# A change to a kernel

A Trainium2 kernel in raw Bass. Each change is traced through the code before it is run; then its result is given, and at the end why.

## The inputs

From the reference program:

~~~python
D_MODEL = 1024
BATCH = 1
SEQ = 256
DEPTH = 2
N_MIXERS = 2
N_HGRN_LAYERS = (DEPTH + 1) // 2
N_DSA_LAYERS = DEPTH // 2
HGRN_EXPAND = 128
HGRN_HEADS = D_MODEL // HGRN_EXPAND
HGRN_DK = HGRN_EXPAND
HGRN_DV = D_MODEL // HGRN_HEADS
HGRN_CHUNK = 32
ATT_HEADS = 16
ATT_HEAD_DIM = D_MODEL // ATT_HEADS
ATT_KV_HEADS = 2
ATT_GROUP = ATT_HEADS // ATT_KV_HEADS
IDX_HEADS = 8
IDX_HEAD_DIM = 64
TOPK_MAX = 256
Q_BLOCK = 128
DSA_SPLITS = (ATT_HEADS * ATT_HEAD_DIM, ATT_KV_HEADS * ATT_HEAD_DIM, ATT_KV_HEADS * ATT_HEAD_DIM,
              IDX_HEADS * IDX_HEAD_DIM, IDX_HEAD_DIM, IDX_HEADS)
DSA_IN_WIDTH = sum(DSA_SPLITS)
REL_BUCKETS = 32
REL_MAX_DIST = 128
D_FF = 2816
CONV_WIDTH = 3
EPS = 1e-6
NEG_BIG = -1e30
TINY = 1e-30
N_EVEN = (DEPTH + 1) // 2
N_ODD = DEPTH // 2
N_NORMS = 6
D_FF_2 = ((8 * D_MODEL // 3 + 127) // 128) * 128
FFN_RES = 0.5
SB_HEADS = 8
SB_HEAD_DIM = 64
SB_WIDTH = SB_HEADS * SB_HEAD_DIM
SB_BLOCK = 128
CONV_CH = D_MODEL // 2
def setup_inputs(seed=0):
    out = dict(first_inputs(seed))
    for name, value in second_inputs(seed + 1).items():
        if name != "x":
            out[name + "_2"] = value
    return out
def setup_inputs(seed=0):
    import zlib
    import numpy as np
    out = dict(_drawn_inputs(seed))
    spreads = {}
    factors = {'gla_b_gate_2': 8.0}
    for name, (base, spread) in spreads.items():
        noise = np.random.default_rng([zlib.crc32(name.encode()), seed]).standard_normal(out[name].shape)
        drawn = base * np.exp(spread * noise) if base else spread * noise
        out[name] = __import__('jax').numpy.asarray(drawn.astype(out[name].dtype))
    for name, factor in factors.items():
        out[name] = (out[name] * factor).astype(out[name].dtype)
    return out
~~~

## The kernel

This version passes the check below. Parts that the changes do not touch are left out, as marked.

~~~python
from contextlib import ExitStack
import math
import numpy as np
import concourse.bass as bass
from concourse import mybir
F32 = mybir.dt.float32
F32R = mybir.dt.float32r
BF16 = mybir.dt.bfloat16
U8 = mybir.dt.uint8
ALU = mybir.AluOpType
ACT = mybir.ActivationFunctionType
AX_X = mybir.AxisListType.X
P = 128
D = 1024
SEQ = 256
NTB = SEQ // P
NK = D // P
# ... lines 18 to 20 left out
RING = 4
# ... lines 22 to 28 left out
ATT_HEADS = 16
# ... lines 30 to 34 left out
GLA_TAU = 16.0
BUCKETS = 32
# ... lines 37 to 42 stand in the diff
    c = np.zeros((P, CONST_COLS), np.float32)
    i = np.arange(P)
    row, col = i[:, None], i[None, :]
    c[:, IDENT:IDENT + P] = np.eye(P)
    c[:, CAUSAL:CAUSAL + P] = np.where(col > row, NEG_BIG, 0.0)
    c[:, STRICT:STRICT + P] = np.where(row >= col, NEG_BIG, 0.0)
# ... lines 49 to 65 left out
    def __call__(self, sem, more=1):
# ... lines 67 to 72 left out
    def take(self, slot, dmas=1):
# ... lines 74 to 80 left out
def build(nc, A, out):
    with ExitStack() as ctx:
        def sb(name, shape, dt=F32):
            return ctx.enter_context(nc.sbuf_tensor(name, shape, dt))
        def sem(name):
            return ctx.enter_context(nc.semaphore(name))
# ... lines 87 to 90 left out
        x_hi = sb("x_hi", [P, NK, SEQ], F32R)
        x_lo = sb("x_lo", [P, NK, SEQ], F32R)
        xn = sb("xn", [P, NTB, D])
        g_hi = sb("g_hi", [P, 2, SEQ], F32R)
        g_lo = sb("g_lo", [P, 2, SEQ], F32R)
        const = sb("const", [P, CONST_COLS])
# ... lines 97 to 102 stand in the diff
        ident = const[:, IDENT:IDENT + P]
        zeros = const[:, ZEROS:ZEROS + 512]
        ssq = small[:, 0:2]
        ms = small[:, 2:4]
        std = small[:, 4:6]
        rstd = small[:, 6:8]
        head_ssq = small[:, 8:24]
        head_ms = small[:, 24:40]
        head_std = small[:, 40:56]
        head_rstd = small[:, 56:72]
        lb = small[:, 72:80]
        one_minus_lb = small[:, 80:88]
# ... lines 115 to 119 left out
        ln_std = small[:, 144:146]
        ln_rstd = small[:, 146:148]
        def words(a, n):
            return arena[:, a:a + n]
        proj = words(0, 16 * 512).rearrange("p (s n) -> p s n", n=512)
        ff_c = words(0, 1024).rearrange("p (b g t) -> p b g t", b=2, g=2)
        ff_s = words(1024, 512).rearrange("p (b t) -> p b t", b=2)
        ff_g = words(1536, 512).rearrange("p (b t) -> p b t", b=2)
        gain_row = words(15360, 1024)
        bias_x = words(8192, 16 * 256).rearrange("p (h c) -> p h c", h=ATT_HEADS)
        row_of, row_src, n_rows = {}, [], 0
        for name, src in [
            ("attn_norm", A["attn_norm"].rearrange("l (c p) -> (l c) p", p=P)),
            ("ffn_norm", A["ffn_norm"].rearrange("l (c p) -> (l c) p", p=P)),
# ... lines 134 to 158 left out
        def col(name, i=0):
            c = row_of[name] + i
            return cols[:, c:c + 1]
# ... lines 162 to 168 left out
        lb_step = sem("lb_step")
        bias_vec_done, bias_vec_copied, bias_out, bias_in = (
            sem("bias_vec_done"), sem("bias_vec_copied"), sem("bias_out"), sem("bias_in"))
        gain_in, gate_in = sem("gain_in"), sem("gate_in")
        h_ready = sem("h_ready")
        rms_sq, rms_ms, rms_std = sem("rms_sq"), sem("rms_ms"), sem("rms_std")
        xn_ready, turned, x_hi_done, x_ready = sem("xn_ready"), sem("turned"), sem("x_hi_done"), sem("x_ready")
        proj_free = [sem(f"proj_free{s}") for s in range(RING)]
        up_half = sem("up_half")
        half_done = sem("half_done")
# ... lines 179 to 183 left out
        gt_hi = [sem(f"gt_hi{b}") for b in range(2)]
        g_ready = sem("g_ready")
        dve_step = sem("dve_step")
# ... lines 187 to 194 left out
        at_mask, at_bias, at_qk, at_max, at_exp, at_tr, at_pt, at_pv = (
            sem("at_mask"), sem("at_bias"), sem("at_qk"), sem("at_max"), sem("at_exp"), sem("at_tr"), sem("at_pt"), sem("at_pv"))
# ... lines 197 to 201 left out
        stored = sem("stored")
# ... lines 203 to 232 left out
        def dsa_views():
            return dict(
                q=words(0, 2048).rearrange("p (c t) -> p c t", t=SEQ), k=words(2048, 512).rearrange("p (c t) -> p c t", t=SEQ),
                qi=words(2560, 1024).rearrange("p (c t) -> p c t", t=SEQ), ki=words(3584, SEQ),
                v=words(3584 + SEQ, SEQ).rearrange("p (b n) -> p b n", b=NTB), w=words(4096, 16),
                w_scaled=words(4112, 16), att_min=words(4128, 32), att_sum=words(4160, 32), att_inv=words(4192, 32),
                relu=words(12288, 6 * 512).rearrange("p (b s) -> p b s", b=6),
# ... lines 240 to 246 stand in the diff
                k=words(1024, 1024).rearrange("p (c t) -> p c t", t=SEQ),
                u=words(2048, 1024).rearrange("p (c t) -> p c t", t=SEQ), gate=words(3072, 1024),
                v=proj[:, 8:10, :], pad=words(5120, 4 * (SEQ + CONV_TAPS - 1)).rearrange("p (c t) -> p c t", c=4),
                co=words(6400, 1024).rearrange("p (c t) -> p c t", t=SEQ), cs=words(7424, 1024).rearrange("p (c t) -> p c t", t=SEQ),
                l=words(9216, 768).rearrange("p (b n) -> p b n", b=2),
                sp=words(9984, 768).rearrange("p (b n) -> p b n", b=2), w=words(10752, 768).rearrange("p (b n) -> p b n", b=2))
# ... lines 253 to 259 left out
        def _(sp):
            ring = Uses()
            def load(slot, pieces):
                u, _ = ring.take(slot, len(pieces))
                sp.wait_ge(slab_ready[slot], u + 1)
                for dst, src in pieces:
                    sp.dma_start(dst, src).then_inc(raw_full[slot], 16)
            def load_four_columns(w, c0, n, stride=RING * SLAB):
                with sp.Fori(0, n) as i:
                    for s in range(RING):
                        sp.wait_ge(slab_ready[s], i + (ring.uses[s] + 1))
                        sp.dma_start(raw_cols(s), col_slab(w, i * stride + (c0 + s * SLAB))).then_inc(raw_full[s], 16)
# ... lines 272 to 276 left out
            def load_ffn(f):
# ... lines 278 to 280 left out
                with sp.Fori(0, NF - 1) as i:
                    sp.wait_ge(slab_ready[0], i + (ring.uses[0] + 1))
                    sp.dma_start(raw_cols(0), col_slab(up, i * SLAB + SLAB)).then_inc(raw_full[0], 16)
                    sp.wait_ge(slab_ready[1], i + (ring.uses[1] + 1))
                    sp.dma_start(raw_cols(1), col_slab(up, i * SLAB + (FF + SLAB))).then_inc(raw_full[1], 16)
                    sp.wait_ge(slab_ready[2], i + (ring.uses[2] + 1))
                    sp.dma_start(raw_rows(2), row_slab(down, i * SLAB)).then_inc(raw_full[2], 16)
# ... lines 288 to 310 left out
            load_ffn(4)
            load(2, [(raw_cols(2, 0, GATE_RANK), col_slab(gla_in, 12 * SLAB, GATE_RANK))])
# ... lines 313 to 321 stand in the diff
            def low(slot, u):
                pool.wait_ge(hi_done[slot], u + 1)
                pool.tensor_tensor(w_lo[slot][:, :], raw[slot][:, :], w_hi[slot][:, :].bitcast(F32), ALU.subtract)\
                    .then_inc(slab_ready[slot], 1)
            def low_one(slot):
                u, _ = ring.take(slot)
# ... lines 328 to 334 left out
            def low_ffn():
# ... lines 336 to 338 left out
                    for s in range(2):
                        low(s, i + ring.uses[s])
                for s in range(3):
                    ring.skip(s, NF - 1)
                low_one(3)
            low_four(3)
            pool.wait_ge(la_gate, 1)
            for hd in range(HG_HEADS):
                k = hgrn_views()["k"][:, hd * SEQ:hd * SEQ + SEQ]
                ins = pool.tensor_scalar(k, k, one_minus_lb[:, hd:hd + 1], None, ALU.mult)
# ... lines 349 to 354 left out
            dsa = dsa_views()
            for tb in range(NTB):
# ... lines 357 to 359 left out
                for g in range(0, ATT_HEADS, 4):
                    S = (tb + 1) * P
                    dst = bias_x[:, g:g + 4, :] if tb else dsa["bias_0"][:, g:g + 4, :]
                    pool.tensor_tensor(dst, bias_x[:, g:g + 4, SEQ - S:SEQ],
                                       dsa["mask"][:, tb, 0:S].unsqueeze(1).broadcast_to([P, 4, S]), ALU.add).then_inc(at_bias, 1)
# ... lines 365 to 378 left out
        def _(act):
            ring, want = Uses(), Tally()
# ... lines 381 to 383 left out
            def fetch(dst, src):
                nonlocal consts
                act.dma_start(dst, src).then_inc(const_in, 16)
                consts += 16
            def link(ins):
                ins.then_inc(act_step, 1)
                act.wait_ge(act_step, want(act_step))
            def high(slot, u, full):
                act.wait_ge(raw_full[slot], full)
                act.wait_ge(slab_used[slot], u + 1)
                act.activation(w_hi[slot][:, :], raw[slot][:, :], ACT.Copy).then_inc(hi_done[slot], 1)
# ... lines 395 to 404 left out
                    act.wait_ge(proj_free[s], made[s] + 1)
            def evacuate(s, dst, scale=1.0):
                act.wait_ge(slab_used[s], ring.uses[s] + 1)
                act.activation(dst, ps[:, 4 + s, :], ACT.Copy, scale=scale).then_inc(proj_free[s], 1)
                made[s] += 1
            def rms(src, ready):
                act.activation(small[:, 152:153], const[:, ZEROS:ZEROS + 1], ACT.Sqrt)
                for tb in range(NTB):
                    ready(tb)
                    act.activation(xn[:, tb, :], src(tb), ACT.Square, accum_out=ssq[:, tb:tb + 1]).then_inc(rms_sq, 1)
                    act.wait_ge(rms_ms, want(rms_ms))
                    act.activation(std[:, tb:tb + 1], ms[:, tb:tb + 1], ACT.Sqrt).then_inc(rms_std, 1)
            def rms_residual(updates):
                rms(lambda tb: h[:, tb, :], lambda tb: act.wait_ge(h_ready, 2 * updates - 1 + tb) if updates else None)
            def split_turned(gains):
                for c in range(NK):
                    if c % 2 == 0:
                        act.wait_ge(turned, want(turned))
                    act.activation(x_hi[:, c, :], ps[:, 4 + c // 2, c % 2 * SEQ:c % 2 * SEQ + SEQ], ACT.Copy,
                                   scale=gains[c]).then_inc(x_hi_done, 1)
            def norm(name, i, updates):
                rms_residual(updates)
                split_turned([col(name, i * NK + c) for c in range(NK)])
            def product_done(tb):
                if tb == 0:
                    act.wait_ge(half_done, products_done + 1)
                else:
                    act.wait_ge(slab_used[3], ring.uses[3] + 1)
            def rms_product():
                nonlocal products_done
                rms(lambda tb: ps[:, 2 * tb:2 * tb + 2, :].rearrange("p b n -> p (b n)"), product_done)
                products_done += 1
            def ffn(conv, f_conv, f):
                b0, b1, b2 = ring.uses[0], ring.uses[1], ring.uses[2]
                m0, m1, m2 = ring.dmas[0], ring.dmas[1], ring.dmas[2]
                q0 = f * NF
# ... lines 441 to 445 left out
                def start_gate(b, i):
                    up_done(b, i)
                    bank = ps[:, 4 + b, :]
                    if conv:
                        for g in range(2):
                            c = i * 2 + (row_of["ffn_conv_w"] + f_conv * 132 + 88 + g * 22 + b)
                            cb = i * 2 + (row_of["ffn_conv_b"] + f_conv * 44 + g * 22 + b)
                            ins = act.activation(ff_c[:, b, g, :], bank[:, g * SEQ:g * SEQ + SEQ], ACT.Identity,
                                                 bias=cols[:, bass.ds(cb, 1)], scale=cols[:, bass.ds(c, 1)])
                        ins.then_inc(conv_in[b], 1)
                    else:
                        act.activation(ff_s[:, b, :], bank[:, 0:SEQ], ACT.Silu).then_inc(silu_done[b], 1)
# ... lines 458 to 468 stand in the diff
                    else:
                        high(0, i + b0, i * 16 + (m0 + 16))
# ... lines 471 to 473 left out
                        conv_silu(0, i)
                    if not last:
# ... lines 476 to 483 stand in the diff
                    body(i, False)
                body(NF - 1, True)
# ... lines 486 to 496 left out
            act.activation(cols[:, 0:n_rows], ps[:, 0:2, :].rearrange("p b n -> p (b n)")[:, 0:n_rows], ACT.Copy).then_inc(cols_ready, 1)
            act.wait_ge(lb_step, 1)
            act.activation(lb_b, lb_a, ACT.Exp).then_inc(lb_step, 1)
# ... lines 500 to 506 left out
            def linear_attention(H, slabs):
                for n, m in enumerate(LEVELS + [P]):
                    for half in halves(la["e"], m):
                        act.wait_ge(la_diff, want(la_diff))
                        act.activation(half, half, ACT.Exp).then_inc(la_exp, 1)
# ... lines 512 to 517 left out
                for tb in range(NTB):
                    act.wait_ge(la_out, want(la_out))
# ... lines 520 to 522 left out
                    at = tb * H
# ... lines 524 to 531 left out
            for s in range(RING):
                evacuate(s, proj[:, 8 + s, :])
                high_one(s)
                if s == 0:
                    act.wait_ge(la_ln_in, 1)
                    act.activation(la["f"], la["f"], ACT.Ln)
                    act.activation(la["ln2"], la["ln2"], ACT.Ln, scale=1.0 / LN_EDGE).then_inc(la_ln, 1)
# ... lines 539 to 545 left out
            act.wait_ge(h_ready, 2 * 1)
# ... lines 547 to 556 left out
            dsa = dsa_views()
            def index_relu(bank):
                act.wait_ge(ix_dots, bank + 1)
                act.activation(dsa["relu"][:, bank, :], ps[:, bank % 4, :], ACT.Relu).then_inc(ix_relu, 1)
# ... lines 561 to 570 left out
            evacuate(0, words(2048, 512), -64 ** -0.5)
            UNITS = NTB * ATT_HEADS
# ... lines 573 to 591 stand in the diff
            high_one(0)
            high_one(1)
            norm("ffn_norm", 1, 3)
            ffn(True, 1, 1)
            def fetch_gain(src):
                act.dma_start(gain_row, src.unsqueeze(0).broadcast_to([P, D])).then_inc(gain_in, 16)
# ... lines 598 to 603 left out
            updates = 5
            for l in range(2):
                pre(l, 0, updates)
                act.wait_ge(h_ready, 2 * updates)
# ... lines 608 to 618 left out
                act.wait_ge(h_ready, 2 * updates)
                fetch_gain(A["norm_g_2"][l, 3])
                if l == 0:
# ... lines 622 to 655 left out
                    for c in range(4):
                        act.wait_ge(cv_back, c // 2 + 1)
                        act.activation(hyb["cs"][:, c, :], ps[:, 2 + c // 2, c % 2 * SEQ:c % 2 * SEQ + SEQ], ACT.Silu,
                                       bias=col("conv_ln_b_2", c), scale=col("conv_ln_g_2", c)).then_inc(cv_silu, 1)
# ... lines 660 to 685 left out
                act.wait_ge(h_ready, 2 * updates)
# ... lines 687 to 694 left out
        def _(dve):
            used, made, want = [0] * RING, [0] * RING, Tally()
# ... lines 697 to 699 left out
            def link(ins):
                ins.then_inc(dve_step, 1)
                dve.wait_ge(dve_step, want(dve_step))
            def flat(bank, n=1):
                return ps[:, bank:bank + n, :].rearrange("p b n -> p (b n)")
            def copy_product(s, at, parts=(P, 512), scale=1.0):
# ... lines 706 to 708 left out
                dst, src = arena[0:parts[0], at:at + parts[1]], ps[0:parts[0], 4 + s, 0:parts[1]]
                dve.tensor_scalar(dst, src, scale, None, ALU.mult).then_inc(proj_free[s], 1)
            def copy_products(n, at):
                for j in range(n):
                    copy_product(j % RING, at + j * 512)
            def copy_four(n, at):
                with dve.Fori(0, n) as i:
                    for s in range(RING):
                        dve.wait_ge(slab_used[s], i + (used[s] + 2))
                        dve.tensor_copy(arena[:, bass.ds(i * 2048 + (at + s * 512), 512)], ps[:, 4 + s, :]).then_inc(proj_free[s], 1)
                for s in range(RING):
                    used[s] += n
                    made[s] += n
            def inverse_rms(tb, half=False):
                one = slice(tb, tb + 1)
                dve.wait_ge(rms_sq, want(rms_sq))
                dve.tensor_scalar(ms[:, one], ssq[:, one], 1.0 / D, EPS, ALU.mult, ALU.add).then_inc(rms_ms, 1)
                dve.wait_ge(rms_std, want(rms_std))
                link(dve.reciprocal(rstd[:, one], std[:, one]))
                if half:
                    link(dve.tensor_scalar(rstd[:, one], rstd[:, one], 0.5, None, ALU.mult))
                return rstd[:, one]
            def split_turned(gains):
                for c in range(NK):
                    if c % 2 == 0:
# ... lines 734 to 760 stand in the diff
            def ffn(conv, f_conv, f):
                q0 = f * NF
                def body(i, last):
                    if conv:
                        for b in range(2):
                            bank = ps[:, 4 + b, :]
                            def tap(g, k):
                                shift = 2 - k
                                c = i * 2 + (row_of["ffn_conv_w"] + f_conv * 132 + k * 44 + g * 22 + b)
                                dst = ff_c[:, b, g, shift:SEQ]
# ... lines 771 to 778 left out
                    for b in range(2):
                        dve.wait_ge(silu_done[b], i + (q0 + 1))
                        if not conv and b == 0:
                            dve.wait_ge(g_ready, i * 2 + 2 * q0)
                        up = ff_c[:, b, 1, :] if conv else ps[:, 4 + b, SEQ:2 * SEQ]
# ... lines 784 to 790 stand in the diff
                        dve.tensor_tensor(w_lo[2][:, :], raw[2][:, :], w_hi[2][:, :].bitcast(F32), ALU.subtract)\
# ... lines 792 to 799 left out
            def linear_attention(la, H, dv, gains):
# ... lines 801 to 803 left out
                def differences(n):
# ... lines 805 to 808 left out
                    if n:
                        dve.wait_ge(la_factors, want(la_factors, 2))
                    for dst, x, y in ((e_lo, r, b_lo), (e_up, b_up, r)):
                        dve.tensor_tensor(dst, x, y, ALU.subtract).then_inc(la_diff, 1)
# ... lines 813 to 820 left out
                for n in range(banks):
                    dve.wait_ge(la_scores, want(la_scores))
# ... lines 823 to 825 left out
                for n, m in enumerate(levels):
                    for t, x, part in ((kt, k, 0), (qt, q, 1)):
                        dve.wait_ge(la_exp, want(la_exp))
                        dve.tensor_tensor(halves(t, m)[part], halves(x, m)[part], halves(e, m)[part], ALU.mult)\
                            .then_inc(la_factors, 1)
                    if n + 1 < len(levels):
# ... lines 832 to 835 left out
                        for bank in range(H // 4):
                            dve.wait_ge(la_scores, want(la_scores))
                            at = scores[:, bank * 1024:bank * 1024 + 1024]\
                                .rearrange("p (b n two m) -> p b n two m", b=8, two=2, m=m)[:, :, :, 1, :]
                            src = flat(2 * (n % 2) + bank).rearrange("p (b n m) -> p b n m", b=8, m=m)
# ... lines 841 to 863 left out
            def low_of_banks(n):
                for b in range(n):
                    dve.wait_ge(x_hi_done, want(x_hi_done))
# ... lines 867 to 878 left out
            dve.tensor_tensor(lb_a, lb_col, lb_col, ALU.subtract).then_inc(lb_step, 1)
# ... lines 880 to 894 left out
            link(ins)
# ... lines 896 to 898 left out
            dve.tensor_tensor(la["f"], la["f"], la["ln2"], ALU.add).then_inc(la_q, 1)
            dve.wait_ge(la_q, 1)
# ... lines 901 to 911 stand in the diff
            copy_product(2, 3072)
# ... lines 913 to 918 left out
            for tb in range(NTB):
                S = (tb + 1) * P
                score = dsa["score"][:, tb, 0:S]
                for hd in range(IDX_HEADS):
                    w = dsa["w_scaled"][:, tb * IDX_HEADS + hd:tb * IDX_HEADS + hd + 1]
                    bank, at = (2 * (1 + hd // 4) + hd % 2, hd // 2 % 2) if tb else (hd % 2, hd // 2)
                    dve.wait_ge(ix_relu, bank + 1)
                    r = dsa["relu"][:, bank, at * S:at * S + S]
                    if hd == 0:
                        dve.tensor_scalar(score, r, w, None, ALU.mult).then_inc(ix_acc, 1)
                    else:
                        dve.wait_ge(ix_acc, tb * IDX_HEADS + hd)
                        dve.scalar_tensor_tensor(score, r, w, score, ALU.mult, ALU.add).then_inc(ix_acc, 1)
            dve.wait_ge(ix_acc, NTB * IDX_HEADS)
            for tb in range(NTB):
                S = (tb + 1) * P
# ... lines 935 to 937 left out
                rest, src = dsa["rest"][:, 0:S], score
                for _ in range(TOP_K // 8):
                    link(dve.max(top8, src))
                    link(dve.match_replace(rest, top8, src, TAKEN))
                    src = rest
                mask = dsa["mask"][:, tb, 0:S]
                link(dve.tensor_scalar(mask, rest, TAKEN, -NEG_BIG, ALU.is_gt, ALU.mult))
                diag = dsa["mask"][:, tb, S - P:S]
                dve.tensor_tensor(diag, diag, const[:, CAUSAL:CAUSAL + P], ALU.subtract).then_inc(at_mask, 1)
            UNITS = NTB * ATT_HEADS
# ... lines 948 to 979 stand in the diff
            for tb in range(NTB):
                r = inverse_rms(tb)
                dve.scalar_tensor_tensor(h[:, tb, :], h[:, tb, :], r, gain_row, ALU.mult, ALU.mult)\
                    .then_inc(h_ready, 1)
            for l in range(2):
                norm("norm_g_2", l * 6)
# ... lines 986 to 988 left out
                if l == 0:
# ... lines 990 to 994 left out
                    dve.tensor_scalar(hyb["k_all"], hyb["k_all"], 64 ** -0.5, None, ALU.mult).then_inc(sb_k, 1)
# ... lines 996 to 1000 left out
                    def convolve(n):
                        for _ in range(n):
# ... lines 1003 to 1005 left out
                            src, dst, w = hyb["pad"][:, c, k:k + SEQ], hyb["co"][:, c, :], col("conv_dw_w_2", k * 4 + c)
                            if k == 0:
                                dve.tensor_scalar(dst, src, w, col("conv_dw_b_2", c), ALU.mult, ALU.add).then_inc(cv_tap, 1)
                            else:
                                dve.wait_ge(cv_tap, want(cv_tap))
                                dve.scalar_tensor_tensor(dst, src, w, dst, ALU.mult, ALU.add).then_inc(cv_tap, 1)
                    def stick_softplus(hd):
# ... lines 1013 to 1015 left out
                        dve.scalar_tensor_tensor(hyb["sp"][:, hd % 2, :], ps[:, hd % 4, 0:3 * P], 0.0, hyb["l"][:, hd % 2, :],
                                                 ALU.max, ALU.add).then_inc(sb_sp, 1)
# ... lines 1018 to 1065 left out
        def _(pe):
            used, made, want = [0] * RING, [0] * RING, Tally()
# ... lines 1068 to 1093 left out
            def project_four(how, n, fresh=None):
                with pe.Fori(0, n) as i:
                    for s in range(RING):
                        pe.wait_ge(slab_ready[s], i + (used[s] + 2))
                        pe.wait_ge(proj_free[s], i + (made[s] + 1))
                        (how(s) if s or fresh is None else how(s, fresh)).then_inc(slab_used[s], 1)
# ... lines 1100 to 1118 left out
                    pe.wait_ge(proj_free[s], made[s] + 1)
            def x_new():
# ... lines 1121 to 1132 stand in the diff
                for s in range(RING):
                    pe.wait_ge(slab_ready[s], used[s] + 2)
                    for tb in range(NTB):
# ... lines 1136 to 1142 left out
                        if s == RING - 1 and tb == 0:
                            ins.then_inc(half_done, 1)
                    ins.then_inc(slab_used[s], 1)
                    used[s] += 1
            def ffn(f):
# ... lines 1148 to 1161 left out
                def down(s, u, i, last):
                    pe.wait_ge(slab_ready[s], u + 2)
                    pe.wait_ge(g_ready, i * 2 + (2 * q0 + 2))
# ... lines 1165 to 1171 stand in the diff
                    ins.then_inc(slab_used[s], 1)
                up(0, 0)
# ... lines 1174 to 1181 left out
            def linear_attention(la, H, dv, between):
# ... lines 1183 to 1192 left out
                for n, m in enumerate(LEVELS):
                    between(n)
                    pe.wait_ge(la_factors, want(la_factors, 2))
# ... lines 1196 to 1199 left out
                def outputs(tb):
                    for hd in range(H):
# ... lines 1202 to 1204 left out
                        ins = pe.matmul(o, la["scores"][:, n * P:n * P + P], v_of(la, tb, hd, dv), start=True, stop=tb == 0,
                                        skip_group_check=True)
                        if tb == 1:
                            ins = pe.matmul(o, la["cross"][:, hd * P:hd * P + P], v_of(la, 0, hd, dv), start=False, stop=True,
                                            skip_group_check=True)
                    ins.then_inc(la_out, 1)
                pe.wait_ge(la_masked, want(la_masked, 1 + len(LEVELS)))
                all_copied()
                outputs(0)
                pe.wait_ge(la_factors, want(la_factors, 2))
# ... lines 1215 to 1217 left out
                pe.wait_ge(la_cross, want(la_cross))
# ... lines 1219 to 1221 left out
            for t in range(n_row_tiles):
                k = min(P, n_rows - t * P)
                ins = pe.transpose(ps[:, t // 4, t % 4 * P:t % 4 * P + k], rows[0:k, t, :], ident[0:k, 0:k])
# ... lines 1225 to 1230 stand in the diff
            la = hgrn_views()
# ... lines 1232 to 1241 stand in the diff
                features(s, 4 + s, 0, P, 0, fresh)
                return tokens(s, 4 + s, P, P, SEQ)
# ... lines 1244 to 1247 left out
            dsa = dsa_views()
            def index_dots(pair):
                tb = min(pair, 1)
                S = (tb + 1) * P
# ... lines 1252 to 1274 left out
            UNITS = NTB * ATT_HEADS
            def queries_keys(n):
# ... lines 1277 to 1285 stand in the diff
                tb = n // ATT_HEADS
                pe.wait_ge(at_exp, n + 1)
# ... lines 1288 to 1319 stand in the diff
                    project_four(feature_slab, 2, x_new())
                    project(token_slab, 0)
                    project(token_slab, 1)
                    pe.wait_ge(sb_k, 1)
                    def stick_logits(hd):
# ... lines 1325 to 1331 left out
                        for c0 in (0, SEQ):
                            ins = pe.matmul(bank[:, c0:c0 + P], ident, const[:, STRICT:STRICT + P], start=False, stop=False,
                                            skip_group_check=True)
# ... lines 1335 to 1365 left out
                    pe.wait_ge(cv_norm, NTB)
                    for c in range(4):
                        for tb in range(NTB):
                            at = c % 2 * SEQ + tb * P
# ... lines 1370 to 1373 left out
                else:
# ... lines 1375 to 1388 left out
                    pe.wait_ge(la_q, 2)
                    def values_and_gates(n):
# ... lines 1391 to 1399 stand in the diff
        "dsa_w_out", "rel_bias", "ffn_w_up", "ffn_conv_w", "ffn_conv_b", "ffn_w_down", "final_norm", "norm_g_2",
        "ffn1_w_in_2", "ffn1_w_out_2", "ffn2_w_in_2", "ffn2_w_out_2", "hyb_w_in_2", "hyb_w_out_2", "conv_dw_w_2",
# ... lines 1402 to 1417 left out
~~~

## The check

Each version is built for the chip and then run in the instruction-level simulator with its race detector on. The run must end, and the outputs must be finite and agree with the reference within bounds. A version can fail by a data race, a semaphore race, a deadlock, NaN or inf, wrong values, a read of memory that it has not written, or a refusal by the build. The simulator fills memory that was never written with NaN and refuses most reads of bytes that still belong to an earlier tile.

## Change 1, to the kernel above

~~~diff
--- before.py
+++ after.py
@@ -37,6 +37,8 @@
 MAX_DIST = 128
 LEVELS = [64, 32, 16, 8, 4, 2, 1]
 DISTS = 3 * P
+WARM, WARM_NORMED = 12, 18
+AT_BANKS = [0, 1, 6, 7]
 IDENT, CAUSAL, STRICT, TRI, ONES, ONEHOT, ZEROS = 0, 128, 256, 384, 512, 640, 1024
 CONST_COLS = ZEROS + 512
 def shape_constants():
@@ -97,6 +99,7 @@
         level_mask = sb("level_mask", [P, len(LEVELS), P], U8)
         cols = sb("cols", [P, 640])
         small = sb("small", [P, 160])
+        rms_diag = sb("rms_diag", [P, NTB, P])
         arena = sb("arena", [P, 16384])
         ps = ctx.enter_context(nc.psum_tensor("ps", [P, 8, 512], F32))
         bias_dram = nc.dram_tensor("bias_rows", (ATT_HEADS, P, DISTS), F32, kind="Internal").ap()
@@ -240,7 +243,7 @@
                 bias_0=words(12288, ATT_HEADS * P).rearrange("p (h c) -> p h c", h=ATT_HEADS),
                 score=words(5120, 512).rearrange("p (b s) -> p b s", b=2), rest=words(5632, SEQ),
                 mask=words(6144, 512).rearrange("p (b s) -> p b s", b=2),
-                a=words(6656, 1024).rearrange("p (b s) -> p b s", b=4), pt=words(7680, 512).rearrange("p (b s) -> p b s", b=2))
+                a=words(6656, 1536).rearrange("p (b s) -> p b s", b=6), pt=words(15360, 1024).rearrange("p (b s) -> p b s", b=4))
         def hyb_views():
             return dict(
                 q=words(0, 1024).rearrange("p (c t) -> p c t", t=SEQ), k_all=words(1024, 1024),
@@ -313,9 +316,10 @@
             load_four_columns(gla_in, 0, 3)
             load_out(gla_out)
             load_ffn(5)
-            sp.wait_ge(h_ready, 2 * 11)
-            sp.dma_start(out[0].rearrange("(b p) d -> p b d", p=P), h[:, :, :]).then_inc(stored, 16)
-            sp.wait_ge(stored, 16)
+            for tb in range(NTB):
+                sp.wait_ge(h_ready, 2 * 11 - 1 + tb)
+                sp.dma_start(out[0, tb * P:tb * P + P, :], h[:, tb, :]).then_inc(stored, 16)
+            sp.wait_ge(stored, 16 * NTB)
         @block.gpsimd
         def _(pool):
             ring = Uses()
@@ -458,11 +462,12 @@
                 def conv_silu(b, i):
                     act.wait_ge(conv_done[b], i + (f_conv * NF + 1))
                     act.activation(ff_s[:, b, :], ff_c[:, b, 0, :], ACT.Silu).then_inc(silu_done[b], 1)
-                def split(b, i):
+                def split(b, i, last):
                     act.wait_ge(gt_done[b], i + (q0 + 2))
-                    if b == 0:
+                    if b == 0 and not last:
                         act.wait_ge(slab_used[2], i + (b2 + 1))
-                    act.activation(g_hi[:, b, :], ff_g[:, b, :], ACT.Copy).then_inc(gt_hi[b], 1)
+                    dst = x_hi if last else g_hi
+                    act.activation(dst[:, b, :], ff_g[:, b, :], ACT.Copy).then_inc(gt_hi[b], 1)
                 def body(i, last):
                     if last:
                         high_one(3)
@@ -476,8 +481,8 @@
                         high(1, i + b1, i * 16 + (m1 + 16))
                     if conv:
                         conv_silu(1, i)
-                    split(0, i)
-                    split(1, i)
+                    split(0, i, last)
+                    split(1, i, last)
                     if not last:
                         high(2, i + b2, i * 16 + (m2 + 16))
                 with act.Fori(0, NF - 1) as i:
@@ -573,19 +578,10 @@
             def exps(n):
                 S = (n // ATT_HEADS + 1) * P
                 act.wait_ge(at_max, n + 1)
-                act.activation(dsa["a"][:, n % 4, 0:S], dsa["a"][:, n % 4, 0:S], ACT.Exp, scale=-1.0,
+                act.activation(dsa["a"][:, n % 6, 0:S], dsa["a"][:, n % 6, 0:S], ACT.Exp, scale=-1.0,
                                bias=dsa["att_min"][:, n:n + 1], accum_out=dsa["att_sum"][:, n:n + 1]).then_inc(at_exp, 1)
-            def copy_turned(n):
-                S = (n // ATT_HEADS + 1) * P
-                act.wait_ge(at_tr, n + 1)
-                if n >= 2:
-                    act.wait_ge(at_pv, n - 1)
-                act.activation(dsa["pt"][:, n % 2, 0:S], ps[:, 2 + n % 2, 0:S], ACT.Copy).then_inc(at_pt, 1)
-            for n in range(UNITS + 2):
-                if n < UNITS:
-                    exps(n)
-                if n >= 2:
-                    copy_turned(n - 2)
+            for n in range(UNITS):
+                exps(n)
                 if n in (6, 10, 14, 18):
                     high_one((n // 4) % 4)
             split_turned([1.0] * NK)
@@ -734,27 +730,34 @@
                         dve.wait_ge(x_hi_done, want(x_hi_done, 2))
                     dve.scalar_tensor_tensor(x_lo[:, c, :], ps[:, 4 + c // 2, c % 2 * SEQ:c % 2 * SEQ + SEQ], gains[c],
                                              x_hi[:, c, :].bitcast(F32), ALU.mult, ALU.subtract).then_inc(x_ready, 1)
+            def norm_block(tb):
+                r = inverse_rms(tb)
+                dve.tensor_scalar(rms_diag[:, tb, :], ident, r, None, ALU.mult).then_inc(xn_ready, 1)
+            def split_normed(name, i):
+                split_turned([col(name, i * NK + c) for c in range(NK)])
             def norm(name, i):
                 for tb in range(NTB):
-                    r = inverse_rms(tb)
-                    dve.tensor_scalar(xn[:, tb, :], h[:, tb, :], r, None, ALU.mult).then_inc(xn_ready, 1)
-                split_turned([col(name, i * NK + c) for c in range(NK)])
+                    norm_block(tb)
+                split_normed(name, i)
             def product_done(tb):
                 if tb == 0:
                     dve.wait_ge(half_done, want(half_done))
                 else:
                     dve.wait_ge(slab_used[3], used[3] + 1)
-            def add_product():
+            def add_product(then=lambda tb: None):
                 for tb in range(NTB):
                     product_done(tb)
                     dve.tensor_tensor(h[:, tb, :], h[:, tb, :], flat(2 * tb, 2), ALU.add).then_inc(h_ready, 1)
+                    then(tb)
             def add_normed_product(half):
-                want(half_done)
                 dve.wait_ge(gain_in, want(gain_in, 16))
                 for tb in range(NTB):
+                    product_done(tb)
+                    dve.tensor_tensor(xn[:, tb, :], flat(2 * tb, 2), gain_row, ALU.mult).then_inc(dve_step, 1)
+                    gained = want(dve_step)
                     r = inverse_rms(tb, half)
-                    link(dve.scalar_tensor_tensor(xn[:, tb, :], flat(2 * tb, 2), r, gain_row, ALU.mult, ALU.mult))
-                    dve.tensor_tensor(h[:, tb, :], h[:, tb, :], xn[:, tb, :], ALU.add).then_inc(h_ready, 1)
+                    dve.wait_ge(dve_step, gained)
+                    dve.scalar_tensor_tensor(h[:, tb, :], xn[:, tb, :], r, h[:, tb, :], ALU.mult, ALU.add).then_inc(h_ready, 1)
             def out_used():
                 for s in range(RING):
                     used[s] += 1
@@ -784,7 +787,8 @@
                         dve.tensor_tensor(ff_g[:, b, :], ff_s[:, b, :], up, ALU.mult).then_inc(gt_done[b], 1)
                     for b in range(2):
                         dve.wait_ge(gt_hi[b], i + (q0 + 1))
-                        dve.tensor_tensor(g_lo[:, b, :], ff_g[:, b, :], g_hi[:, b, :].bitcast(F32), ALU.subtract)\
+                        lo, hi = (x_lo, x_hi) if last else (g_lo, g_hi)
+                        dve.tensor_tensor(lo[:, b, :], ff_g[:, b, :], hi[:, b, :].bitcast(F32), ALU.subtract)\
                             .then_inc(g_ready, 1)
                     if not last:
                         dve.wait_ge(hi_done[2], i + (used[2] + 1))
@@ -901,11 +905,11 @@
             dve.wait_ge(bias_out, 16)
             linear_attention(la, HG_HEADS, P, [col("hgrn_gate_norm")] * NK)
             out_used()
-            add_product()
-            norm("ffn_norm", 0)
+            add_product(norm_block)
+            split_normed("ffn_norm", 0)
             ffn(True, 0, 0)
-            add_product()
-            norm("attn_norm", 1)
+            add_product(norm_block)
+            split_normed("attn_norm", 1)
             dsa = dsa_views()
             copy_product(0, 3584)
             copy_product(1, 2560)
@@ -948,32 +952,41 @@
             def logits(n):
                 tb, hd = divmod(n, ATT_HEADS)
                 S = (tb + 1) * P
-                slot = n % 4
+                slot = n % 6
                 dve.wait_ge(at_bias, 4 * tb + hd // 4 + 1)
                 dve.wait_ge(at_qk, n + 1)
+                if n >= 6:
+                    dve.wait_ge(at_tr, n - 5)
+                bias = bias_x[:, hd, :] if tb else dsa["bias_0"][:, hd, :]
+                dve.tensor_tensor_reduce(dsa["a"][:, slot, 0:S], ps[:, AT_BANKS[n % 4], 0:S], bias, 1.0, 3.0e38, ALU.add, ALU.min,
+                                         dsa["att_min"][:, n:n + 1]).then_inc(at_max, 1)
+            def copy_turned(n):
+                S = (n // ATT_HEADS + 1) * P
+                dve.wait_ge(at_tr, n + 1)
                 if n >= 4:
-                    dve.wait_ge(at_tr, n - 3)
-                bias = bias_x[:, hd, :] if tb else dsa["bias_0"][:, hd, :]
-                dve.tensor_tensor_reduce(dsa["a"][:, slot, 0:S], ps[:, n % 2, 0:S], bias, 1.0, 3.0e38, ALU.add, ALU.min,
-                                         dsa["att_min"][:, n:n + 1]).then_inc(at_max, 1)
+                    dve.wait_ge(at_pv, n - 3)
+                dve.tensor_copy(dsa["pt"][:, n % 4, 0:S], ps[:, 2 + n % 2, 0:S]).then_inc(at_pt, 1)
             def normalise(tb):
                 a, z = tb * ATT_HEADS, (tb + 1) * ATT_HEADS
                 dve.wait_ge(at_exp, z)
                 link(dve.reciprocal(dsa["att_inv"][:, a:z], dsa["att_sum"][:, a:z]))
                 dve.wait_ge(at_pv, z)
                 dve.tensor_tensor(xn[:, tb, :].rearrange("p (h d) -> p h d", d=64),
-                                  flat(4 + 2 * tb, 2).rearrange("p (h d) -> p h d", d=64),
+                                  flat(4, 2).rearrange("p (h d) -> p h d", d=64),
                                   dsa["att_inv"][:, a:z].unsqueeze(2).broadcast_to([P, ATT_HEADS, 64]), ALU.mult)\
                     .then_inc(xn_ready, 1)
-            for n in range(UNITS):
-                logits(n)
-                if n == ATT_HEADS + 5:
+            for n in range(UNITS + 3):
+                if n < UNITS:
+                    logits(n)
+                if n >= 3:
+                    copy_turned(n - 3)
+                if n == ATT_HEADS + 3:
                     normalise(0)
             normalise(1)
             split_turned([1.0] * NK)
             out_used()
-            add_product()
-            norm("ffn_norm", 1)
+            add_product(norm_block)
+            split_normed("ffn_norm", 1)
             ffn(True, 1, 1)
             add_product()
             dve.wait_ge(gain_in, want(gain_in, 16))
@@ -1121,12 +1134,21 @@
                 return want(x_ready, NK) - NK
             def x_split(n=NK):
                 pe.wait_ge(x_ready, want(x_ready, n))
-            def turn():
+            def keep_warm(n):
+                z = zeros.bitcast(BF16)
+                for _ in range(n):
+                    pe.matmul(ps[:, 7, :], z[:, 0:P], z[:, 0:512], start=True, stop=True, skip_group_check=True)
+            def turn(src=None):
                 for tb in range(NTB):
                     pe.wait_ge(xn_ready, want(xn_ready))
                     for c in range(NK):
                         at = c % 2 * SEQ + tb * P
-                        ins = pe.transpose(ps[:, 4 + c // 2, at:at + P], xn[:, tb, c * P:c * P + P], ident)
+                        dst = ps[:, 4 + c // 2, at:at + P]
+                        if src is None:
+                            ins = pe.matmul(dst, h[:, tb, c * P:c * P + P], rms_diag[:, tb, :], start=True, stop=True,
+                                            skip_group_check=True)
+                        else:
+                            ins = pe.transpose(dst, src[:, tb, c * P:c * P + P], ident)
                         if tb == NTB - 1 and c % 2 == 1:
                             ins.then_inc(turned, 1)
             def project_out(fresh=None):
@@ -1165,7 +1187,8 @@
                     for tb in range(NTB):
                         for b in range(2):
                             for half in range(2):
-                                a = (g_hi[:, b, tb * P:tb * P + P], g_lo[:, b, tb * P:tb * P + P])
+                                hi, lo = (x_hi, x_lo) if last else (g_hi, g_lo)
+                                a = (hi[:, b, tb * P:tb * P + P], lo[:, b, tb * P:tb * P + P])
                                 ins = three(ps[:, 2 * tb + half, :], a, weights(s, b * D + half * 512, 512), False, last and b == 1)
                         if last and tb == 0:
                             ins.then_inc(half_done, 1)
@@ -1225,6 +1248,7 @@
             ins.then_inc(rows_turned, 1)
             pe.matmul(ps[0:ATT_HEADS, 2, 0:DISTS], rel_bias_sb[0:BUCKETS, :], const[0:BUCKETS, ONEHOT:ONEHOT + DISTS],
                       start=True, stop=True).then_inc(bias_vec_done, 1)
+            keep_warm(8)
             turn()
             project_four(feature_slab, 2, x_new())
             project_four(token_slab, 1)
@@ -1232,10 +1256,12 @@
             pe.wait_ge(la_q, 1)
             pe.wait_ge(la_k, 1)
             linear_attention(la, HG_HEADS, P, lambda n: half_token_slab(n // 2, n % 2))
-            turn()
+            turn(xn)
             project_out(x_new())
+            keep_warm(WARM)
             turn()
             ffn(0)
+            keep_warm(WARM)
             turn()
             fresh = x_new()
             def index_keys_and_values(s):
@@ -1277,9 +1303,9 @@
                 tb, hd = divmod(n, ATT_HEADS)
                 S = (tb + 1) * P
                 a = hd % 2 * 64
-                if n >= 2:
-                    pe.wait_ge(at_max, n - 1)
-                pe.matmul(ps[:, n % 2, 0:S], dsa["q"][a:a + 64, hd // 2, tb * P:tb * P + P],
+                if n >= 4:
+                    pe.wait_ge(at_max, n - 3)
+                pe.matmul(ps[:, AT_BANKS[n % 4], 0:S], dsa["q"][a:a + 64, hd // 2, tb * P:tb * P + P],
                           dsa["k"][a:a + 64, hd // (ATT_HEADS // 2), 0:S], start=True, stop=True, skip_group_check=True)\
                     .then_inc(at_qk, 1)
             def turn_probs(n):
@@ -1288,32 +1314,38 @@
                 if n >= 2:
                     pe.wait_ge(at_pt, n - 1)
                 for sb_ in range(tb + 1):
-                    ins = pe.transpose(ps[:, 2 + n % 2, sb_ * P:sb_ * P + P], dsa["a"][:, n % 4, sb_ * P:sb_ * P + P], ident)
+                    ins = pe.transpose(ps[:, 2 + n % 2, sb_ * P:sb_ * P + P], dsa["a"][:, n % 6, sb_ * P:sb_ * P + P], ident)
                 ins.then_inc(at_tr, 1)
             def values(n):
                 tb, hd = divmod(n, ATT_HEADS)
                 pe.wait_ge(at_pt, n + 1)
                 kv = hd // (ATT_HEADS // 2) * 64
-                o = ps[:, 4 + 2 * tb + hd // 8, hd % 8 * 64:hd % 8 * 64 + 64]
+                if n == ATT_HEADS:
+                    pe.wait_ge(xn_ready, turned_blocks + 1)
+                o = ps[:, 4 + hd // 8, hd % 8 * 64:hd % 8 * 64 + 64]
                 for sb_ in range(tb + 1):
-                    ins = pe.matmul(o, dsa["pt"][:, n % 2, sb_ * P:sb_ * P + P], dsa["v"][:, sb_, kv:kv + 64],
+                    ins = pe.matmul(o, dsa["pt"][:, n % 4, sb_ * P:sb_ * P + P], dsa["v"][:, sb_, kv:kv + 64],
                                     start=sb_ == 0, stop=sb_ == tb, skip_group_check=True)
                 ins.then_inc(at_pv, 1)
-            for n in range(UNITS + 3):
+            turned_blocks = want(xn_ready, 0)
+            for n in range(UNITS + 4):
                 if n < UNITS:
                     queries_keys(n)
                 if 2 <= n < UNITS + 2:
                     turn_probs(n - 2)
-                if n >= 3:
-                    values(n - 3)
-            pe.wait_ge(xn_ready, want(xn_ready, 0) + NTB)
-            turn()
+                if n >= 4:
+                    values(n - 4)
+            pe.wait_ge(xn_ready, turned_blocks + NTB)
+            turn(xn)
             project_out(x_new())
+            keep_warm(WARM)
             turn()
             ffn(1)
             for l in range(2):
+                keep_warm(WARM_NORMED)
                 turn()
                 ffn(2 + 2 * l)
+                keep_warm(WARM_NORMED)
                 turn()
                 if l == 0:
                     hyb = hyb_views()
@@ -1391,9 +1423,10 @@
                         for tb in range(NTB):
                             half_token_slab(n % RING, tb)
                     linear_attention(la, GLA_HEADS, SLAB, values_and_gates)
-                    turn()
+                    turn(xn)
                     fresh = x_new()
                 project_out(fresh if l else None)
+                keep_warm(WARM_NORMED)
                 turn()
                 ffn(3 + 2 * l)
 _INS = ["x", "attn_norm", "ffn_norm", "hgrn_w_in", "hgrn_w_out", "hgrn_gate_norm", "hgrn_lower_bounds", "dsa_w_in",
~~~

### Trace

1. Hunks in order.
- Constants `WARM, WARM_NORMED`, `AT_BANKS = [0, 1, 6, 7]`.
- New SBUF `rms_diag` [128, 2, 128] F32, 1 KiB per partition.
- `a` grows to 6 slots at words 6656..8191; `pt` moves to 15360..16383, 4 slots.
- Final store split per block on `h_ready` 21, 22; `stored` 32.
- ACT `split`: the last trip writes `x_hi[:, b, :]` and skips `slab_used[2]`.
- ACT loses `copy_turned`; `exps` uses n % 6.
- DVE: `norm_block` makes a diagonal; `add_product(then)`; `add_normed_product` reshaped; `lo, hi` on the last trip.
- DVE attention: `copy_turned` moved here, lag 3; `normalise` uses banks 4, 5 for both blocks.
- PE: `keep_warm` on bank 7, `turn` by matmul with `rms_diag`, last `down` reads x_hi/x_lo, attention banks and lags, `turn(xn)` at three places.

2. Space. Arena is 16384 words = 64 KiB. x_hi and x_lo are 8 KiB each, xn 8, h presumably 8, const 6, cols 2.5, level_mask 0.875; raw and w slabs are left out. The growth is 1 KiB and the total cannot be formed here.

3. `a`: 6656 + 1536 = 8192, where `bias_x` begins (8192..12287). `relu` and `bias_0` share 12288: relu ends at 15360, bias_0 is 16*128 = 2048 words, ending 14336. `pt` 15360..16383 starts past relu. `gain_row` is words(15360, 1024), exactly pt's bytes. Does a gain fetch race with pt? Fetches for the final norm come after `ffn(True, 1, 1)` on ACT by `fetch_gain`, which is issued after ACT's norm and ffn, whose waits on `turned` follow the PE's last `values`. That closes it. Before attention, does anything use 15360 up? HGRN views may (proj is 0..8191; other parts are left out), but the first `copy_turned` on DVE follows `at_tr` 1, long after HGRN's output was multiplied and projected. `bias_x` is loaded earlier and not at 15360.

4. The old `a` slots were 6656..7679 and old pt 7680..8191, so slots 4 and 5 take bytes that pt had. `qi` at 2560..3583, `rest` 5632..5887 and `mask` 6144..6655 lie below. No overlap.

5. PE attention, n from 0. `queries_keys(n)` writes bank [0,1,6,7][n%4]; for n >= 4 it waits `at_max` n-3, i.e. logits(n-4) read that bank. n=4: at_max 1. Good. `index_dots` used banks 0..3 earlier through `bank % 4`; the relu reads finish before scores, and at_bias follows at_mask. Does n=0 overwrite bank 0 without waiting for index relu? Old code wrote banks 0 and 1 likewise; the intervening lines are left out. Banks 6 and 7 at n=2, 3: previously they were written by block 1's values at n=16 or later. Who used banks 6 and 7 before? `evacuate(s)` and `copy_product(s)` read bank 4+s, so slots 2 and 3 of the projections lie there. In the attention region `project` of the DSA products writes bank 4+s: are the reads of banks 6 and 7 finished before qk(2)? The PE's wait before q and k may cover this: q and k are themselves evacuated (`evacuate(0, words(2048, 512), -64 ** -0.5)` is the k copy, the last shown), and ACT/DVE copies are in queue order, engine by engine. `copy_product(2, 3072)` on DVE precedes the scores and mask. `all_copied` is a helper seen waiting `proj_free[s], made[s] + 1` over s; whether it stands before attention is in the lines left out.

6. That question can be narrowed. ACT evacuations complete in queue order, and queries read q from these. For qk(0), PE must wait for q (words 0..2047) and k (2048..), written from several slots; banks 4 and 5 for the values at n=0 already needed projection copies done in the passing code, with old values(0) far behind at_mask. Old qk(0) to qk(1) needed q, which is made of four 512-word products, one per slot, bank 4+s, s = 0..3. q is read in full over heads, hd//2 up to 7, and the first four heads need q chunks 0 and 1, product 0. A wait on all of `proj_free` is the natural form, but its line is unseen. The printed text shows no race.

7. `turn_probs(n)`: waits at_exp n+1 and, for n >= 2, `at_pt` n-1, so copy_turned(n-2) has left bank 2 + n%2. `values(n)` waits at_pt n+1 and writes banks 4 and 5. DVE `copy_turned(n)`: at_tr n+1; n >= 4 waits at_pv n-3, so values(n-4) has read slot n%4. DVE logits n >= 6 waits at_tr n-5, so turn_probs(n-6) has read slot n%6. These match exactly.

8. Deadlock test. DVE order: L0, L1, L2, L3 C0, L4 C1, ... PE order: Q0, Q1, Q2 T0, Q3 T1, Q4 T2 V0, Q5 T3 V1.
- L3 needs Q3: PE reaches Q3 after T0, which needs exp 0, after L0. Fine. C0 needs T0.
- Q4 needs L0. T2 needs at_pt 1 = C0, done at DVE trip 3. V0 needs C0.
- L4 needs Q4; C1 needs T1. T3 at PE trip 5 needs C1 (DVE trip 4). L5 needs Q5, before T3.
- L6 needs T0 (at_tr 1). General: Lk needs Qk, preceded on PE by T(k-3), which needs C(k-5) from trip k-2, and by V(k-5), which needs C(k-5). C(k-3) at trip k needs T(k-3), PE trip k-1, before Qk, and V(k-7), PE trip k-3. Satisfied.

9. `normalise(0)` stands at n = 19, after L19 and C16. It waits at_exp 16 and at_pv 16. V15 is at PE trip 19 after Q19 and T17. T17 needs C15 (DVE trip 18) and exp 17; V15 needs C15. So at_pv 16 arrives. Then V16 at PE trip 20 waits `xn_ready` turned_blocks+1, from normalise(0). Before V16 stand Q20 (needs L16) and T18 (needs C16, done). PE blocks there until normalise runs, and DVE's needs lie earlier. C16 runs at trip 19 before normalise: needs T16, PE trip 18, and at_pv 13. No cycle.

10. `turned_blocks = want(xn_ready, 0)` gives the current tally, presumably, as `want(xn_ready, 0) + NTB` did before. The final `turn(xn)` after it then waits on the same values. normalise(1) waits at_pv 32, reading banks 4 and 5; bank collision with PE transposes into banks 4..7? `pe.wait_ge(xn_ready, turned_blocks + NTB)` closes that. Bank 6 and 7 reads by logits precede normalise(1) in DVE order, but DVE overlap is covered since xn_ready completes after. ACT `high_one` in the loop at n in (6, 10, 14, 18): PE does not use these slabs until projecting.

11. DVE reads bank 2+n%2 while PE writes the other; bank-level exclusive. V writes banks 4 and 5 only, normalise reads them after at_pv 16 and V16 waits. `att_inv` link is waited. No collision. `tensor_copy` from PSUM to SBUF F32 is legal.

12. `keep_warm` writes bank 7 with bf16 zeros. `zeros` is const[:, 1024:1536] F32; bitcast to BF16 gives 1024 columns, `0:512` valid. Is bank 7 being read at those times? Cases: after project_out, bank 7's readers were `split_turned` (x_hi, x_lo from banks 4..7), which project_out's x_new waited on through x_ready NK. In project_out only banks 0..3 are written, as `flat(2 * tb, 2)` reads them. x_ready 8 means DVE's read is done, itself after ACT's x_hi_done. Closed for turns followed by project_out(x_new()).

13. After ffn: bank 4+b with b in 0..1 is the up bank; banks 6, 7 are not ffn's. `x_ready` waits inside ffn likewise cover the split. In the hybrid, `project_out(fresh if l else None)` then keep_warm: for l = 0, fresh is none, and bank 7 users were the stick heads or convolution (`ps[:, 2 + c//2]`, `hd % 4`), and projection copies. Those copies feed project_out's operand. For l = 1, `turn(xn)` then x_new. Closed where printed. `keep_warm(8)` at the start: bank 7 written before turn writes it, same queue; row transposes occupy t // 4 banks 0, 1, rel_bias bank 2. Does const reach SBUF first? The transposes already read `ident` of the same tensor, and the `rel_bias_sb` matmul the ONEHOT columns; zeros are loaded in that tensor as one DMA unless the left-out fetch splits it.

14. `turn()` by matmul: out = h[:, tb, chunk].T @ diag(r), so element [d, t] = h[t, d] r[t]. Correct; F32 both. start=True clears bank bits over the quadrants, but each matmul overwrites only its own columns and leaves others' data, by the Trainium skill's PSUM page, so packed turns are sound. fp32 output. Exactness: an fp32 matmul with a diagonal; the skill does not state lost bits. `norm_block` reading `ident` and writing rms_diag[tb]: previous reader PE's turn is done before the next write since `turned` gated the splits that preceded.

15. Does anyone write `h` while PE reads it in turn? The next `add_product` waits half_done, after it. And with `then=norm_block`, DVE updates h[1] while PE turns h[0]: disjoint. But PE's turn(tb=0) writes banks 4..7, and keep_warm writes 7. During add_product, DVE reads bank flat(2*tb, 2) = 0..3. Fine. ACT's rms(h) waits `h_ready` 2*updates-1+tb: block 0 ready at 2u-1, matching per-block order. ACT writes xn as Square scratch. Does xn have a reader? turn no longer reads it in norms.

16. add_product(norm_block) order: h0 add, wait rms_sq from ACT (needs h_ready 2u-1: given), ms, std, reciprocal linked, diag. Then product_done(1), which does not depend on DVE. The `want` calls for half_done: product_done(0) once. No deadlock. Does norm_block read h? No; ACT does, after h_ready. `norm_block`'s `rstd` is linked. Final: `ffn(True,1,1)`, `add_product()` plain.

17. `add_normed_product`: DVE reads flat(2*tb, 2) while ACT's `rms_product` Square reads the same banks: `rms(lambda tb: ps[:, 2 * tb:2 * tb + 2, :]..., product_done)`. ACT starts on half_done; DVE's product_done(0) starts on the same half_done and runs `tensor_tensor(xn[:, tb, :], flat(2*tb, 2), gain_row, ...)`. Nothing orders the two reads. Worse, ACT writes its Square result to `xn[:, tb, :]`, and DVE writes the gained product to the very same `xn[:, tb, :]`. Is there a line between them? DVE waits `rms_sq` only inside `inverse_rms`, after issuing the multiply; ACT waits `rms_ms` only after its Square. So Square's discarded output and DVE's product both land in xn[tb] unordered: a write-write race.

18. Could the ACT Square be moved to another target in a hunk? The printed `rms` has `act.activation(xn[:, tb, :], src(tb), ACT.Square, accum_out=...)` and the diff leaves it. In the former code DVE first called inverse_rms and only then wrote xn, ordered by rms_sq. The guard was lost. Also banks 0 and 1 are read by ACT and DVE together; the PSUM page lists reads against reads as PSUM_COLLISION.

19. Remaining: last-trip `x_hi[:, b, :]` in ffn. PE `up` for the last trip reads x_hi chunks 0 and 1; ACT writes after `gt_done[b]`, which follows the up products of b. For b=0, up(1) of the last trip may still read x_hi chunk 0 when split(0) writes it. In body order, DVE makes gt_done[0] after silu_done[0]; in the conv case it comes after both banks' taps, but without conv only b = 0 is needed before gt_done[0]. DVE waits `g_ready` only for the earlier trip. The up(1) placement and waits are left out; a second possible race.

20. Forecast. The riskiest finding is step 17: xn[tb] written by ACT and DVE off the same half_done, on every normed product, with shared-bank reads besides; it is met at the first `add_normed_product`, in the second program's layer 0. Step 19 may show first in that ffn but rests on unseen lines. No build refusal or deadlock was found. A data race is expected.

Verdict before the run: it fails with a data race (chance of passing: 6 in 100).

### Result

The version failed with a data race.

~~~text
PsumBankConflict: PSUM bank conflict (core 0): Activation READ(ps) and the earlier DVE READ(ps) both use PSUM bank 0, partitions 0-31, and nothing orders them: the earlier instruction is DVE instruction #704 and engine Activation is only synchronized with DVE instructions through #703.
Prior Instruction I-3144 : DVE TensorTensor wait:S[half_done]>=5 out=[dt.float32@xn_set:[[2048, 128], [1, 1024]]] in=[dt.float32@ps_set:[[4096, 128], [1, 1024]], dt.float32@arena_set+15360:[[16384, 128], [1, 1024]]] op=AluOpType.mult  update:S[dve_step]++1
Current Instruction I-1492 : ACT Activation wait:S[half_done]>=5 out=[dt.float32@xn_set:[[2048, 128], [1, 1024]], dt.float32@small_set:[[160, 128], [1, 1]]] in=[dt.float32@ps_set:[[4096, 128], [1, 1024]], 0, 1, 0] func=ActivationFunctionType.Square  update:S[rms_sq]++1
~~~

## Trying a fix

Steps 17 and 18 hold: DVE #704 (I-3144) and Activation I-1492 both wait only `half_done>=5` and read bank 0. Both also write `xn`. A repair can start the gain multiply after `rms_sq`; placing it after the `rms_ms` increment preserves its overlap with ACT's Sqrt.

~~~diff
--- before.py
+++ after.py
@@ -716,8 +716,9 @@
                     used[s] += n
                     made[s] += n
-            def inverse_rms(tb, half=False):
+            def inverse_rms(tb, half=False, meanwhile=lambda: None):
                 one = slice(tb, tb + 1)
                 dve.wait_ge(rms_sq, want(rms_sq))
                 dve.tensor_scalar(ms[:, one], ssq[:, one], 1.0 / D, EPS, ALU.mult, ALU.add).then_inc(rms_ms, 1)
+                meanwhile()
                 dve.wait_ge(rms_std, want(rms_std))
                 link(dve.reciprocal(rstd[:, one], std[:, one]))
@@ -754,8 +755,8 @@
                 for tb in range(NTB):
                     product_done(tb)
-                    dve.tensor_tensor(xn[:, tb, :], flat(2 * tb, 2), gain_row, ALU.mult).then_inc(dve_step, 1)
-                    gained = want(dve_step)
-                    r = inverse_rms(tb, half)
-                    dve.wait_ge(dve_step, gained)
+                    def apply_gain():
+                        dve.tensor_tensor(xn[:, tb, :], flat(2 * tb, 2), gain_row, ALU.mult).then_inc(dve_step, 1)
+                        want(dve_step)
+                    r = inverse_rms(tb, half, apply_gain)
                     dve.scalar_tensor_tensor(h[:, tb, :], xn[:, tb, :], r, h[:, tb, :], ALU.mult, ALU.add).then_inc(h_ready, 1)
             def out_used():
~~~

Waiting for `rms_sq` orders both the bank reads and the writes of `xn` after Square. The multiply is counted in `dve_step`, so the wait in the reciprocal's `link` covers it before the update of `h`. ACT's Sqrt depends only on `rms_ms`, so no cycle arises, and no space is added. The main risk is a later fault in the second program, such as a bank 7 reader beside `keep_warm` in left-out lines. Chance of passing: 80 in 100.

The patched version passed the check.

The pass confirms that holding the gain multiply behind `rms_sq` removes the conflict. Both engines still write `xn`, now in order, Square first; the patched version was not run on a chip. It cures the fault. It gives up the multiply's overlap with Square, and keeps the one allowed beside Sqrt. The wait in `product_done(tb)` is now redundant there, since Activation passes the same wait before Square, though its `want(half_done)` still keeps the tally. The forecast's bank 7 risk, which rested on left-out lines, brought no failure. No other place to mend is seen in the printed lines.

## Why change 1 failed

The Trainium skill's page "PSUM — Partial Sum Buffer" gives the rule: two engines on one bank and quadrant collide, reads against reads included, with error 1004 and mostly wrong data when they overlap. Before the change, `add_normed_product` called `inverse_rms` first, and its `rms_sq` wait held back DVE's PSUM read and its `xn` write. A chip would be harmed on overlap; not run.

The trace in hindsight. Steps 17 and 18 decided it: the unordered reads named there are what the checker reported. The count of 5 fits the first `add_normed_product`, as forecast, after four plain `add_product` calls. One detail is false: step 13 counts the stick heads among the users of bank 7, but the expressions it quotes, `hd % 4` and `2 + c//2`, reach only banks 0 to 3; the projection copies of bank 4 + s, which it also names, do reach bank 7, and the verdict does not rest on this. Step 19's second possible race on `x_hi` in the last trip rested on left-out `up` lines; the patched version leaves that code as it was and passes, so the simulator finds it ordered. Steps 5 and 6, on earlier readers of banks 6 and 7, also leaned on unseen waits, and step 13 partly; the pass settles them for the simulator only.

To carry over. When an operation on a PSUM product is moved ahead of the wait that followed another engine's read of it, check whether that wait alone kept the two engines off one bank, reads included, and off a shared scratch output.
